# A change to a kernel

A Trainium2 kernel in raw Bass. Each change is traced through the code before it is run; then its result is given, and at the end why.

## The inputs

From the reference program:

~~~python
D_MODEL = 1024
BATCH = 1
SEQ = 512
DEPTH = 2
N_MIXERS = 2
N_HGRN_LAYERS = (DEPTH + 1) // 2
N_DSA_LAYERS = DEPTH // 2
HGRN_EXPAND = 128
HGRN_HEADS = D_MODEL // HGRN_EXPAND
HGRN_DK = HGRN_EXPAND
HGRN_DV = D_MODEL // HGRN_HEADS
HGRN_CHUNK = 32
ATT_HEADS = 16
ATT_HEAD_DIM = D_MODEL // ATT_HEADS
ATT_KV_HEADS = 2
ATT_GROUP = ATT_HEADS // ATT_KV_HEADS
IDX_HEADS = 8
IDX_HEAD_DIM = 64
TOPK_MAX = 256
Q_BLOCK = 128
DSA_SPLITS = (ATT_HEADS * ATT_HEAD_DIM, ATT_KV_HEADS * ATT_HEAD_DIM, ATT_KV_HEADS * ATT_HEAD_DIM,
              IDX_HEADS * IDX_HEAD_DIM, IDX_HEAD_DIM, IDX_HEADS)
DSA_IN_WIDTH = sum(DSA_SPLITS)
REL_BUCKETS = 32
REL_MAX_DIST = 128
D_FF = 2816
CONV_WIDTH = 3
EPS = 1e-6
NEG_BIG = -1e30
TINY = 1e-30
N_MIXERS_2 = 3
GRID_W = 64
N_HEADS = 16
HEAD_DIM = D_MODEL // N_HEADS
N_KV_HEADS = 4
ROPE_THETA = 10000.0
HY_ORDER = 2
HY_EMB_DIM = 33
HY_FILTER_WIDTH = 64
HY_FAST_DECAY = 0.3
HY_SLOW_DECAY = 1.5
HY_TARGET = 1e-2
S5_GROUP = 16
def setup_inputs(seed=0):
    out = dict(first_inputs(seed))
    for name, value in second_inputs(seed + 1).items():
        if name != "x":
            out[name + "_2"] = value
    return out
def setup_inputs(seed=0):
    import zlib
    import numpy as np
    out = dict(_drawn_inputs(seed))
    spreads = {}
    factors = {'rel_bias': 4.501,
     'ffn_conv_b': 3.834,
     'norm1_g_2': 4.652,
     'norm2_g_2': 6.547,
     'final_g_2': 2.957,
     'attn_q_gain_2': 8.0,
     'attn_k_gain_2': 8.0,
     'hy_conv_b_2': 4.749,
     'hy_f_b1_2': 4.105,
     'hy_f_b2_2': 3.017,
     'hy_f_freq_2': 8.0,
     'ffn_conv_b_2': 8.0}
    for name, (base, spread) in spreads.items():
        noise = np.random.default_rng([zlib.crc32(name.encode()), seed]).standard_normal(out[name].shape)
        drawn = base * np.exp(spread * noise) if base else spread * noise
        out[name] = __import__('jax').numpy.asarray(drawn.astype(out[name].dtype))
    for name, factor in factors.items():
        out[name] = (out[name] * factor).astype(out[name].dtype)
    return out
~~~

## The kernel

This version passes the check below. Parts that the changes do not touch are left out, as marked.

~~~python
import math
from contextlib import ExitStack
import numpy as np
import concourse.bass as bass
from concourse import mybir
F = mybir.dt.float32
R = mybir.dt.float32r
ALU = mybir.AluOpType
ACTF = mybir.ActivationFunctionType
AX_X = mybir.AxisListType.X
MUL, ADD, SUB = ALU.mult, ALU.add, ALU.subtract
L = 512
# ... lines 13 to 24 left out
GROUPS = ((0, 4), (4, 8), (8, 11))
ACT_RING = 10
NE, NADA = 4, 7
STAT, OTHER, OB, HB = 7, 3, 3, 7
OBANK = 5
LEVEL_BANKS = (2, 4, 5, 6)
ORDER = [0, 1, 2, 3, None, 4, 5, 6, 7, 8]
LAG = 2
FFN_R = (2, 6, 11, 15)
UNITS = {"dsa": [(j, tt, 128 * (tt + 1)) for j in range(8) for tt in range(4)],
         "attn": [(j, tt, L) for j in range(8) for tt in range(4)]}
# ... lines 36 to 41 stand in the diff
    return 2 * (u % 2) + e
def turn_bank(u, e):
    return (4, 6, 7)[(2 * u + e) % 3]
def level_slot(h, n):
    return (9 * h + n) % NE
def level_before(h, n):
    k = 9 * h + n - NE
    return divmod(k, 9) if k >= 0 else None
def level_bank(h, n):
    return LEVEL_BANKS[(10 * h + ORDER.index(n)) % 4]
ADA = {0: (0, 0, 6), 1: (0, 6, 6), 2: (1, 0, 12)}
ADA_SLOTS = 24
# ... lines 54 to 71 left out
def shape_constants():
# ... lines 73 to 103 left out
    tl = np.linspace(0.0, 1.0, L, dtype=f32)
# ... lines 105 to 107 left out
    z = np.concatenate([tl[:, None], np.cos(a2), -np.sin(a2)], axis=1).astype(f32)
    c["zT"] = z[order].T
    deltas = np.abs(np.linspace(math.log(1e-2) / 1.5, math.log(1e-2) / 0.3, D, dtype=f32))
    decay = np.exp(-tl[:, None] * deltas[None, :]).astype(f32)
# ... lines 112 to 122 left out
    def then_inc(self, sem, by):
        return self
# ... lines 125 to 149 left out
    def tensor_tensor(self):
        return self.e.tensor_tensor if self.e else nothing
# ... lines 152 to 155 left out
    def scalar_tensor_tensor(self):
        return self.e.scalar_tensor_tensor if self.e else nothing
# ... lines 158 to 198 left out
def stream_plan(A):
# ... lines 200 to 203 left out
    def w(key, *parts):
# ... lines 205 to 208 left out
        items.append(dict(key=key, parts=placed, kt=parts[0].shape[1], n=at, i=len(items)))
# ... lines 210 to 212 left out
    def ffn(stage, up, down):
# ... lines 214 to 232 left out
    ffn("ffn0", A["ffn_w_up"][0], A["ffn_w_down"][0])
# ... lines 234 to 244 left out
    ffn("ffn1", A["ffn_w_up"][1], A["ffn_w_down"][1])
# ... lines 246 to 251 left out
    ffn("ffn2", A["ffn_w_up_2"][0], A["ffn_w_down_2"][0])
# ... lines 253 to 258 left out
    ffn("ffn3", A["ffn_w_up_2"][1], A["ffn_w_down_2"][1])
    first_after = next(it["i"] for it in items if it["key"] == ("hy", "out", 0))
    total = 0
    for it in items:
# ... lines 263 to 269 left out
def build(nc, A, out):
    ctx = ExitStack()
    with ctx:
# ... lines 273 to 276 left out
        banks8 = ctx.enter_context(nc.psum_tensor("ps", [128, 8, 512], F))
        ps = [banks8[:, b, :] for b in range(8)]
# ... lines 279 to 296 left out
        mod = sb([128, 96])
# ... lines 298 to 300 left out
        scratch = nc.dram_tensor("bias_by_distance", (16, 128, 640), F, kind="Internal")
# ... lines 302 to 304 left out
        with ExitStack() as st:
            H = Memory()
# ... lines 307 to 320 left out
        with ExitStack() as st:
            S = Memory()
# ... lines 323 to 368 left out
        def w_views(it):
            n = it["kt"] * it["n"]
# ... lines 371 to 404 left out
        def taps(dst, src, offset):
            found = []
            for tap in range(3):
                sh = tap - offset
                if sh < 0:
                    found.append((tap, dst[:, -sh:L], src[:, 0:L + sh]))
                elif sh > 0:
                    found.append((tap, dst[:, 0:L - sh], src[:, sh:L]))
# ... lines 413 to 425 left out
        def pe_program(pe):
            mark, at, end = signals.mark, signals.at, signals.end
            freed = [None] * 8
            def wait_bank(b):
                for event in freed[b] or ():
                    pe.wait_ge(*at(*event))
# ... lines 432 to 434 left out
            def product(o, pairs, first, last, **kw):
                for i, ((ah, al), (bh, bl)) in enumerate(pairs):
                    f, l = first and i == 0, last and i == len(pairs) - 1
                    pe.matmul(o, al, bh, start=f, stop=False, **kw)
                    pe.matmul(o, ah, bl, start=False, stop=False, **kw)
                    m = pe.matmul(o, ah, bh, start=False, stop=l, **kw)
                return m
# ... lines 442 to 444 left out
            def project(sem, key, banks, done, then, tile=None, ready=None, rows=None, cols=(0, 1)):
# ... lines 446 to 448 left out
                rows = rows or range(it["kt"])
                wait_weights(key)
                if rows[0] == 0:
                    for j in cols:
                        wait_bank(banks[j])
                for k in rows:
                    for event in ready(k):
                        pe.wait_ge(*at(*event))
                    for j in cols:
                        bk = banks[j]
                        c = slice(128 * j, 128 * j + 128)
                        last = k == it["kt"] - 1
                        m = product(ps[bk][:, :], [((a[:, k, c], b[:, k, c]), tile(k))], k == 0, last)
# ... lines 462 to 468 stand in the diff
                wait_weights(key)
                c = slice(128 * j, 128 * j + 128)
                for k in rows:
# ... lines 472 to 478 stand in the diff
                wait_weights(key)
                c = slice(128 * tt, 128 * tt + 128)
                for k in range(NT):
                    for event in ready(k):
                        pe.wait_ge(*at(*event))
                    m = product(o, [((hh[:, k, c], hl[:, k, c]), (a[:, k, c0:c0 + n], b[:, k, c0:c0 + n]))], k == 0, k == NT - 1)
                return m
            def sums(bank, squares, first, last, of=range(4)):
                for tt in of:
                    m = pe.matmul(ps[bank][32 * tt:32 * tt + 32, 0:128], ones[:, 0:32], squares[:, 128 * tt:128 * tt + 128],
# ... lines 489 to 497 left out
            def normalise(stage, i):
                spread(0, i, (stage,))
                for b in FB:
                    freed[b] = [("t", stage, 7)]
            def spread_half(stage, i, half):
                blocks = (2 * half, 2 * half + 1)
                spread(0, i, (stage, half), blocks)
                for tt in blocks:
                    freed[FB[tt]] = [("t", stage, half, 7)]
            def squared_half(r, half):
                for j in (6, 7):
                    pe.wait_ge(*at("sq", r, 0, j, half))
                    sums(STAT, sq[j % 2], False, j == NT - 1, (2 * half, 2 * half + 1)).then_inc(
                        *mark("pe_stat", ("sq_used", r, 0, j, half), *([("stat", r, half)] if j == NT - 1 else [])))
            def halved_end(sem, r, key, banks, ready, tile, squared):
                kt = items[key]["kt"]
                stage, i = NEXT[r]
                for j in range(2):
                    b = banks[1][j]
                    wait_bank(b)
                    project_half(key, j, 0, b, range(kt), ready, tile).then_inc(*mark(sem, ("res", r, 6 + j, 0)))
                    freed[b] = [("x", r, 6 + j, 0)]
# ... lines 520 to 536 stand in the diff
                                  skip_group_check=True)
                return m
            def token_squared(j):
                if j is None:
                    wait_bank(STAT)
                    pe.wait_ge(*at("acc", LAST, 0, 3))
                else:
                    pe.wait_ge(*at("sq", LAST, 0, j))
                token_sums(sq[0 if j == 4 else 1], j is None, False, range(4)).then_inc(*mark("pe_stat", ("sq_used", LAST, 0, j)))
            def token_squares(half, j):
                pe.wait_ge(*at("sq", LAST, 0, j, half))
                token_sums(sq[j - 6], False, j == NT - 1, (2 * half, 2 * half + 1)).then_inc(
                    *mark("pe_stat", ("sq_used", LAST, 0, j, half), *([("stat", LAST, half)] if j == NT - 1 else [])))
            def turned(tt, part):
                half, b = tt // 2, TURNED[tt % 2][part]
                wait_bank(b)
                for i in range(4):
                    j = 4 * part + i
                    pe.wait_ge(*(at("xg", j) if j < 6 else at("xg", j, half)))
                    m = pe.transpose(ps[b][:, 128 * i:128 * i + 128], xg[:, j, 128 * tt:128 * tt + 128], ident[:, :])
                m.then_inc(*mark("pe_end", ("out_turned", tt, part)))
                freed[b] = [("out", tt, part)]
            def last_end(sem, key, banks, ready, tile):
                kt = items[key]["kt"]
                for j in range(2):
                    b = banks[1][j]
                    wait_bank(b)
                    project_half(key, j, 0, b, range(kt), ready, tile).then_inc(*mark(sem, ("res", LAST, 6 + j, 0)))
                    freed[b] = [("x", LAST, 6 + j, 0)]
# ... lines 566 to 569 left out
                for j in range(2):
                    b, part = banks[0][j], (kt - 2, kt // 2)[j]
                    wait_bank(b)
                    project_half(key, j, 1, b, range(part), ready, tile)
# ... lines 574 to 578 left out
                        turned(1, 1)
                    project_half(key, j, 1, b, range(part, kt), ready, tile).then_inc(
                        *mark(sem, ("res", LAST, 6 + j, 1), *([("used", key)] if j else [])))
                pe.wait_ge(*at("rms", "final2", 0))
                token_squares(1, 6)
                turned(2, 0)
                turned(3, 0)
                token_squares(1, 7)
                turned(2, 1)
                turned(3, 1)
            def halved_start(sem, r, keys, banks, done, then):
                stage, i = NEXT[r]
                ready = lambda half, k: [("h", stage, half, k, "hi"), ("h", stage, half, k, "lo")]
                for n in range(2):
                    for b in banks[n]:
                        wait_bank(b)
                for k in range(NT):
                    for n in range(2):
                        for j in range(2):
                            project_half(keys[n], j, 0, banks[n][j], (k,), lambda k: ready(0, k))
                    if k == 2:
                        squared_half(r, 1)
                    elif k == 5:
                        spread_half(stage, i, 1)
                for n in range(2):
                    for k in range(NT):
                        for j in range(2):
                            m = project_half(keys[n], j, 1, banks[n][j], (k,), lambda k: ready(1, k))
                            if k == NT - 1:
                                m.then_inc(*mark(sem, done[n][j], *([("used", keys[n])] if j else [])))
                                freed[banks[n][j]] = then[n][j]
            def residual(sem, r, keys, banks, ready, tile=None, stats=True, gain=False, amid=None, late=None):
# ... lines 611 to 619 left out
                for n in range(4):
# ... lines 621 to 624 left out
                    if amid and n == 0:
                        rows, between = amid
                        project(sem, keys[n], banks[n % 2], names, then, tile=tile, ready=ready, rows=range(rows))
                        between()
                        project(sem, keys[n], banks[n % 2], names, then, tile=tile, ready=ready, rows=range(rows, NT))
                    elif r in NEXT and n == 3:
                        halved_end(sem, r, keys[n], banks, ready, tile, squared)
                    elif r == LAST and n == 3:
                        last_end(sem, keys[n], banks, ready, tile)
                    elif stats and n == 3:
                        project(sem, keys[n], banks[n % 2], names, then, tile=tile, ready=ready, cols=(0,))
                        squared(4)
                        squared(5)
                        project(sem, keys[n], banks[n % 2], names, then, tile=tile, ready=ready, cols=(1,))
                    else:
                        project(sem, keys[n], banks[n % 2], names, then, tile=tile, ready=ready)
                        if r == LAST and n == 2:
# ... lines 642 to 644 left out
                if stats and r != LAST and r not in NEXT:
                    squared(6)
                    squared(7)
            def begin():
                pe.wait_ge(*at("onehot"))
                pe.wait_ge(*at("rel_bias"))
                for i in range(2):
                    pe.matmul(ps[5 + i][0:16, 0:320], relb[:, :], oh[:, 320 * i:320 * i + 320], start=True, stop=True).then_inc(
                        *mark("pe_begin", ("bias_mm", i)))
                    freed[5 + i] = [("bias", i)]
                pe.wait_ge(*at("ones"))
                pe.wait_ge(*at("ident"))
                for j in range(NT + 2):
# ... lines 658 to 669 left out
                    freed[b] = [("x", 0, j)]
            def hgrn():
                kw = dict(skip_group_check=True)
                ready = lambda k: [("h", "hgrn", k, "hi"), ("h", "hgrn", k, "lo")]
                for c in range(4):
# ... lines 675 to 679 left out
                    for k in range(NT):
                        for event in ready(k):
                            pe.wait_ge(*at(*event))
                        for tt in range(4):
                            t = slice(128 * tt, 128 * tt + 128)
                            m = product(ps[tt][:, 0:256], [((hh[:, k, t], hl[:, k, t]), (a[:, k, :], b[:, k, :]))], k == 0, k == NT - 1)
                            if k == NT - 1:
                                m.then_inc(*mark("pe_hgrn", ("i_mm", c, tt), *([("used", key)] if tt == 3 else [])))
                                freed[tt] = [("i", c, tt)]
# ... lines 689 to 691 left out
                def head(h, rows):
                    project("pe_hgrn", ("hgrn", "fq", h), (0, 1), [("f_mm", h), ("q_mm", h)], [[("k_raw", h)], [("q", h)]], ready=ready, rows=rows)
                def scores(h, n, bk):
# ... lines 695 to 715 left out
                    freed[bk] = [("collect", h, n)]
                def values(h):
# ... lines 718 to 735 left out
                    freed[OB] = [("o", h)]
                def head_sums(h):
# ... lines 738 to 740 left out
                    freed[HB] = [("rms", "head", h)]
                def head_spread(h):
# ... lines 743 to 745 left out
                    freed[HB] = [("m", h)]
# ... lines 747 to 763 left out
            def ffn(n):
                stage, sem = f"ffn{n}", "pe_ffn"
# ... lines 766 to 768 left out
                def ada_finish(upto):
                    blocks = ADA[n][2]
                    for b in range(done[0], upto):
                        if b < blocks - 1:
                            wait_bank(ada_bank(n, b))
                            freed[ada_bank(n, b)] = [("ada_turned", n, b)]
# ... lines 775 to 794 left out
                def ada_last():
                    ada_finish(ADA[n][2])
                    freed[6] = [("ada_turned", n, ADA[n][2] - 1)]
                for gi, (p0, p1) in enumerate(GROUPS):
                    for p in range(p0, p1):
                        if p == 0:
                            halved_start(sem, r0 - 1, [(stage, part, 0) for part in ("gate", "up")], ((0, 1), (2, 3)),
                                         [[(f"{part}_mm", n, i) for i in range(2)] for part in ("gate", "up")],
                                         [[[(part, n, i)] for i in range(2)] for part in ("gate", "up")])
# ... lines 804 to 817 left out
            def attend(stage, logits, value, M):
                units = UNITS[stage]
                n, sem = len(units), f"pe_{stage}"
                def turn(u):
                    keys = units[u][2]
                    for e in range(2):
# ... lines 824 to 830 left out
                        freed[b] = [("pt", stage, u, e)]
                def values_of(u):
# ... lines 833 to 835 left out
                    elif tt == 0:
                        for part in ("hi", "lo"):
                            pe.wait_ge(*at("h", f"{stage}_o", j - 1, part))
# ... lines 839 to 846 left out
                def values(j):
                    if j:
                        for part in ("hi", "lo"):
                            pe.wait_ge(*at("h", f"{stage}_o", j - 1, part))
# ... lines 851 to 1136 left out
        def act_program(act):
# ... lines 1138 to 1154 left out
            def rms(dst, bank, n, done, name):
                act.wait_ge(*at(*done))
                act.activation(dst, ps[bank][:, 0:dst.shape[1]], ACTF.Sqrt, bias=eps[:, 0:1], scale=1024.0 / n).then_inc(
# ... lines 1158 to 1170 left out
            def rms_half(r, half):
# ... lines 1172 to 1174 left out
                act.activation(rb[i][p, 0:128], ps[STAT][p, 0:128], ACTF.Sqrt, bias=eps[p, 0:1], scale=1024.0 / D).then_inc(
# ... lines 1176 to 1194 left out
            def squares_half(r, j, half):
                hs = HALVES[half]
                act.wait_ge(*at("x", r, j, half))
                act.wait_ge(*at("sq_used", r, 0, j - 2))
                act.activation(sq[j % 2][:, hs], x[:, j, hs], ACTF.Square).then_inc(*mark("act_sq", ("sq", r, 0, j, half)))
            def squares(r, j, gain):
                if j == 4:
                    act.activation(warm[:, :], eps[:, :], ACTF.Sqrt).then_inc(*mark("act_stat"))
                for i in ((0, 1) if gain else (0,)):
# ... lines 1204 to 1212 left out
                    act.activation(dst[:, :], x[:, j, :], ACTF.Square, scale=g).then_inc(*mark("act_sq", ("sq", r, i, j)))
            def last_end():
                for half in range(2):
# ... lines 1216 to 1220 left out
                    act.wait_ge(*at("stat", LAST, half))
                    act.activation(root[:, 2 * half:2 * half + 2], ps[STAT][:, 2 * half:2 * half + 2], ACTF.Sqrt, bias=eps[:, 0:1], scale=1024.0 / D).then_inc(
# ... lines 1223 to 1225 left out
            def rows(tt):
                act.wait_ge(*at("inverse", "final2", tt // 2))
                act.wait_ge(*at("out_turned", tt, 0))
                act.activation(ot[:, tt, 0:512], ps[TURNED[tt % 2][0]][:, :], ACTF.Copy, scale=root[:, tt:tt + 1]).then_inc(*mark("act_end", ("out", tt, 0)))
# ... lines 1230 to 1256 left out
            def hgrn():
# ... lines 1258 to 1272 left out
                def head_inputs(h):
# ... lines 1274 to 1280 left out
                    act.activation(H.K[i][:, :], ps[0][:, :], ACTF.Sigmoid, scale=-1.0).then_inc(*mark("act_hgrn", ("k_raw", h)))
# ... lines 1282 to 1286 left out
                    act.activation(H.P[i][:, :], H.P[i][:, :], ACTF.Identity, bias=lbt[:, 2, h:h + 1], scale=lbt[:, 3, h:h + 1]).then_inc(
                        *mark("act_hgrn", ("f", h)))
                    act.activation(H.K[i][:, :], H.K[i][:, :], ACTF.Copy, scale=lbt[:, 3, h:h + 1]).then_inc(*mark("act_hgrn", ("k", h)))
                def head_rms(h):
                    rms(rb[0][:, 128 * (h % 2):128 * (h % 2) + 128], HB, 128, ("o2_sum", h), ("head", h))
                def head_diagonal(h):
# ... lines 1293 to 1296 left out
                    for tt in range(4):
                        act.activation(rb[1][:, 128 * tt:128 * tt + 128], rb[0][:, 128 * (h % 2):128 * (h % 2) + 128], ACTF.Copy,
                                       scale=block_of[:, tt:tt + 1]).then_inc(*mark("act_stat", ("diagonal", h)))
# ... lines 1300 to 1303 left out
                def collect(h, n):
                    act.wait_ge(*at("scores", h, n))
                    if n < 7:
                        act.wait_ge(*at("collect", h, None))
                        bl = 1 << n
                        o, src = (t.rearrange("p (t q) -> p t q", t=4) for t in (H.S[h % 2][:, :], ps[level_bank(h, n)]))
                        for s in range(0, 128, 2 * bl):
                            act.copy(o[s:s + bl, :, s + bl:s + 2 * bl], src[s:s + bl, :, s + bl:s + 2 * bl]).then_inc(
# ... lines 1312 to 1315 left out
                    dst, src = (H.SO[:, 0:512], slice(0, 512)) if n == 8 else (H.SO[:, 512:768], slice(0, 256))
                    act.copy(dst, ps[level_bank(h, n)][:, src]).then_inc(*mark("act_hgrn", ("collect", h, n)))
                head_inputs(0)
                ahead(("hgrn", "fq", 0))
                for h in range(8):
# ... lines 1321 to 1345 left out
                    act.activation(ht[i][:, :], ps[OB][:, :], ACTF.Copy, scale=v("gate_norm")).then_inc(*mark("act_hgrn", ("o", h)))
# ... lines 1347 to 1366 left out
            def ffn(n, before):
# ... lines 1368 to 1372 left out
                def conv(cv, tile, b, dst, name):
                    wt, bias = cv
                    act.activation(dst[:, :], ps[b][:, :], ACTF.Identity, bias=bias(tile), scale=wt(offset, tile)).then_inc(
# ... lines 1376 to 1439 left out
            def dsa(before):
                fence(before)
                def load_bias(j):
                    for h in (2 * j, 2 * j + 1):
                        src = bass.AP(tensor=scratch, offset=128 * 640 * h + 127, ap=[[639, 128], [1, 512]])
                        if j >= 2:
                            act.wait_ge(*at("logits_read", "dsa", 4 * (j - 2) + 3, h % 2))
                        act.dma_start(S.T[h % 4][:, :], src).then_inc(*mark(f"ld_T{h % 4}", ("T", h), by=16))
# ... lines 1448 to 1479 left out
                for c in range(4):
                    for i in range(2):
                        j, b = 2 * c + i, ((0, 1) if c % 2 else (2, 3))[i]
                        act.wait_ge(*at("dq_mm", j))
                        act.activation(S.q[:, j, :], ps[b][:, :], ACTF.Copy, scale=0.125).then_inc(*mark("act_dsa", ("dq", j)))
                    ahead(("dsa", "q", c))
                def soften(u, e):
# ... lines 1487 to 1491 left out
                    act.activation(P, P, ACTF.Exp, bias=S.nm[:, c:c + 1], scale=1.0, accum_out=S.sm[:, c:c + 1]).then_inc(
# ... lines 1493 to 1496 left out
            def end_and_modulated():
                rms(rb[0][:, 0:128], STAT, D, ("stat", 8, 0), ("final",))
                act.wait_ge(*at("mean", "attn"))
                act.activation(rb[1][:, 0:128], rb[1][:, 0:128], ACTF.Sqrt, bias=eps[:, 0:1], scale=1024.0 * 1024.0 / D).then_inc(
                    *mark("act_stat", ("rms", "attn")))
                shifted("attn", 0, ("ffn1", "down", len(GROUPS) - 1, 3))
            def attention(before):
                fence(before)
                waiting = []
                def rotate(n, b, gain):
# ... lines 1507 to 1510 left out
                    act.activation(T.qg[i][:, :], ps[b][:, :], ACTF.Copy, scale=gain).then_inc(*mark("act_attn", ("rot_g", n)))
# ... lines 1512 to 1514 left out
                def turn(new, banks, gain):
# ... lines 1516 to 1518 left out
                    for i, n in enumerate(new):
                        rotate(n, banks[i], gain)
# ... lines 1521 to 1532 left out
                def soften(u, e):
# ... lines 1534 to 1536 left out
                    act.activation(T.P[c][:, :], ps[logit_bank(u, e)][:, :], ACTF.Exp, bias=T.nm[:, c:c + 1], scale=T.rq[:, q:q + 1],
# ... lines 1538 to 1542 left out
            def hyena(before):
# ... lines 1544 to 1560 left out
                def tokens(i):
                    for half in range(2):
# ... lines 1563 to 1567 left out
                        src = ps[token_bank(i, half)][:, :].rearrange("p (t c) -> p t c", t=2)
                        act.copy(sdz(i, 2)[:, 2 * half:2 * half + 2], src).then_inc(*mark("act_hy", ("z", i, half)))
                def skip(i):
                    o, cq = divmod(i, 4)
                    for ct in range(2):
# ... lines 1573 to 1576 left out
                        act.activation(Y.tv[ct][:, :], Y.u[:, j, :], ACTF.Copy, scale=v("skip", 8 * o + j)).then_inc(*mark("act_hy", ("skip", i, ct)))
# ... lines 1578 to 1581 left out
                for c in range(12):
                    for i in range(2):
                        t, b = 2 * c + i, ((2, 3), (0, 1))[c % 2][i]
                        act.wait_ge(*at("u_mm", t))
                        act.activation(Y.u[:, t, :], ps[b][:, :], ACTF.Identity, bias=v("hy_cb", t), scale=v("hy_cw", 24 + t)).then_inc(
# ... lines 1587 to 1630 left out
            ffn(0, "hgrn")
# ... lines 1632 to 1634 left out
            ffn(1, "dsa")
# ... lines 1636 to 1638 left out
            ffn(2, "attn")
# ... lines 1640 to 1642 left out
            ffn(3, "hy")
        def dve_program(dve):
# ... lines 1645 to 1650 left out
            def split_low(number):
# ... lines 1652 to 1654 left out
                n, w = it["kt"] * it["n"], it["w"]
# ... lines 1656 to 1661 left out
            def low(dst, src, high, sem, name):
                dve.wait_ge(*at(*name, "hi"))
                dve.tensor_tensor(dst, src, high.bitcast(F), SUB).then_inc(*mark(sem, (*name, "lo")))
# ... lines 1665 to 1669 left out
            def shifted(stage, r, gain, shift, then=None, within=None):
                dve.wait_ge(*at("spread", stage))
                for j in range(NT + 1):
# ... lines 1673 to 1677 left out
                    if j:
# ... lines 1679 to 1682 left out
                            m = dve.tensor_tensor(hl[:, k, :], t[:, :], high, SUB)
                        else:
                            m = dve.scalar_tensor_tensor(hl[:, k, :], t[:, :], mod[:, shift + k:shift + k + 1], high, ADD, SUB)
                        m.then_inc(*mark("dve_h", ("h", stage, k, "lo")))
                        if k == 1 and within:
                            within()
                if then:
                    ahead(then)
            def normalise(stage, i, r, gain, shift=None, then=None, within=None):
                inverse(rb[i][:, 0:128], (stage,))
                shifted(stage, r, gain, shift, then, within)
# ... lines 1694 to 1706 stand in the diff
                inverse(rb[i][0:64, 0:128], (stage, 0))
                added(r, 6, 1)
                for half, hs in enumerate(HALVES):
                    own = banks8[:, FB[2 * half]:FB[2 * half] + 2, 0:128]
                    pieces = lambda t: t.rearrange("p (t q) -> p t q", t=2)
                    dve.wait_ge(*at("spread", stage, half))
                    for j in range(NT + 1):
                        if j < NT:
                            dve.wait_ge(*(at("x", r, j) if j < 6 else at("x", r, j, half)))
                            if j >= 2:
                                dve.wait_ge(*at("h", stage, half, j - 2, "lo"))
                            dve.scalar_tensor_tensor(pieces(ht[j % 2][:, hs]), pieces(x[:, j, hs]), gain(j), own, MUL, MUL).then_inc(
                                *mark("dve_h", ("t", stage, half, j)))
                        if j:
                            k = j - 1
                            dve.wait_ge(*at("h", stage, half, k, "hi"))
                            t, high = ht[k % 2][:, hs], hh[:, k, hs].bitcast(F)
                            if shift is None:
                                m = dve.tensor_tensor(hl[:, k, hs], t, high, SUB)
                            else:
                                m = dve.scalar_tensor_tensor(hl[:, k, hs], t, mod[:, shift + k:shift + k + 1], high, ADD, SUB)
# ... lines 1728 to 1733 left out
            def modulated(r, layer, gain, first, then):
                stage, base = NEXT[r][0], 48 * layer + 8 * first
                dve.wait_ge(*at("mod", 2 if layer else 1, ADA[2 if layer else 1][2] - 1))
                dve.tensor_scalar(g1c[:, :], mod[:, base + 8:base + 16], 1.0, None, ADD).then_inc(*step("g1", stage, 0))
# ... lines 1738 to 1741 left out
            def accumulate(r, j, gain):
                for i in ((0, 1) if gain else (0,)):
# ... lines 1744 to 1747 left out
                    dve.tensor_tensor(total[:, :], total[:, :], one[:, :], ADD).then_inc(*mark("dve_acc", ("acc", r, i, j)))
            def gained(j, hs, name):
                dve.wait_ge(*at("x", *((LAST, j) if len(name) == 2 else (LAST, *name[1:]))))
                dve.tensor_scalar(xg[:, j, hs], x[:, j, hs], v("final2", j), 32.0, MUL, MUL).then_inc(*mark("dve_x", name))
            def last_end():
                for half in range(2):
                    for j in (6, 7):
                        if half and j == 7:
                            rows(0)
                            rows(1)
                        added(LAST, j, half)
                        gained(j, HALVES[half], ("xg", j, half))
                    inverse(root[:, 2 * half:2 * half + 2], ("final2", half))
                rows(2)
                rows(3)
            def rows(tt):
# ... lines 1764 to 1766 left out
            def residual(r, banks, keys, scale=None, stats=True, gain=False, late=None):
                ended[r] = banks, scale
                for n in range(4):
                    if r in NEXT and n == 3:
# ... lines 1771 to 1773 left out
                    if r == LAST and n == 3:
                        last_end()
                        break
                    for i in range(2):
                        j, b = 2 * n + i, banks[n % 2][i]
                        dve.wait_ge(*at("res", r, j))
                        dve.wait_ge(*at("x", r - 1, j))
                        if scale is None:
                            m = dve.tensor_tensor(x[:, j, :], x[:, j, :], ps[b][:, :], ADD)
                        else:
                            m = dve.scalar_tensor_tensor(x[:, j, :], ps[b][:, :], mod[:, scale + j:scale + j + 1], x[:, j, :], MUL, ADD)
# ... lines 1785 to 1787 left out
                        if r == LAST:
# ... lines 1789 to 1802 left out
                    dve.tensor_copy(x[:, j, :], ps[j % 4][:, :]).then_inc(*mark("dve_x", ("x", 0, j)))
                split_low(0)
            def hgrn():
# ... lines 1806 to 1815 left out
                dve.tensor_scalar(lbt[:, 3, :], lbt[:, 2, :], -1.0, 1.0, MUL, ADD).then_inc(*mark("dve_hgrn", ("lb", 5)))
# ... lines 1817 to 1841 left out
                def collect(h, n):
# ... lines 1843 to 1847 left out
                    src = ps[level_bank(h, n)][:, :].rearrange("p (t q) -> p t q", t=4)
                    dve.wait_ge(*at("scores", h, n))
                    if n == 0:
# ... lines 1851 to 1853 left out
                        m = dve.tensor_tensor(o, src, mask, MUL)
                    else:
                        dve.wait_ge(*at("collect", h, 3 if n is None else n - 1))
                        m = dve.copy_predicated(o, mask.bitcast(mybir.dt.uint32), src)
# ... lines 1858 to 1893 left out
            def ffn(n, before):
                stage = f"ffn{n}"
                convs0, convs1, offset = conv_weights(n)
                r0, slot = FFN_R[n], 0
                scale = None if n < 2 else scale_of(stage)
                fence(before)
                def conv(cv, tile, b, dst, name):
                    dve.wait_ge(*at(name + "_0", n, tile))
                    found = taps(dst, ps[b], offset)
                    for k, (tap, o, i) in enumerate(found):
                        last = k == len(found) - 1
                        dve.scalar_tensor_tensor(o, i, cv[0](tap, tile), o, MUL, ADD).then_inc(
# ... lines 1906 to 1908 left out
                def ada_end(b):
# ... lines 1910 to 1914 left out
                    dve.tensor_tensor(mod[:, c0:c0 + 4], t.rearrange("p (c i) -> p c i", i=32)[:, :, 0], v("ada_b", c0, 4), ADD).then_inc(
                        *mark("dve_ada", ("mod", n, b)))
# ... lines 1917 to 1919 left out
                def ada(slot):
                    if n not in ADA:
                        return
                    for k in ada_steps(n, slot):
# ... lines 1924 to 1926 left out
                        if f == 0:
                            if b >= 2:
                                ada_end(b - 2)
                                dve.wait_ge(*at("mod", n, b - 2))
                            dve.wait_ge(*at("cact"))
                            m = dve.tensor_scalar(a, w[:, :], cact[:, 0:1], None, MUL)
                        else:
                            dve.wait_ge(*at("ada", n, k - 1))
                            m = dve.scalar_tensor_tensor(a, w[:, :], cact[:, f:f + 1], a, MUL, ADD)
                        m.then_inc(*mark("dve_ada", ("ada", n, k)))
                for gi, (p0, p1) in enumerate(GROUPS):
                    for p in range(p0, p1):
# ... lines 1939 to 1963 left out
                        if gi and p == p0:
                            residual(r0 + gi - 1, ((0, 1), (4, 5)), [(stage, "down", gi - 1, j) for j in range(4)], scale, stats=False)
# ... lines 1966 to 1999 left out
            def dsa(before):
# ... lines 2001 to 2008 left out
                for tt in range(1, 4):
                    keys, o = 128 * (tt + 1), S.sel[tt]
                    for h in range(8):
                        dve.wait_ge(*at("relu", n))
                        src = S.relu[n % 2][:, 0:keys]
# ... lines 2014 to 2035 left out
                def soften(u):
# ... lines 2037 to 2039 left out
                    for e in range(2):
                        dve.wait_ge(*at("T", 2 * j + e))
                        dve.tensor_tensor_reduce(S.P[c + e][:, 0:keys], ps[logit_bank(u, e)][:, 0:keys],
                                                 S.T[(2 * j + e) % 4][:, 384 - 128 * tt:512], 1.0, -3e38, ADD, ALU.max, S.mx[:, c + e:c + e + 1]).then_inc(
# ... lines 2044 to 2049 left out
            def end_and_modulated():
                dve.wait_ge(*at("mod", 0, ADA[0][2] - 1))
                dve.tensor_scalar(g1c[:, :], mod[:, 8:16], 1.0, None, ADD).then_inc(*step("g1", "attn", 0))
# ... lines 2053 to 2072 left out
            def attention(before):
                fence(before)
                waiting = dict(middle=[], end=[])
                def rotate_middle(n):
# ... lines 2077 to 2096 left out
                    if n < 4:
                        dve.tensor_tensor(T.t2[i][:, :], T.t2[i][:, :], T.qg[i][:, :], ADD).then_inc(*mark("dve_attn", ("rot_t", n)))
                    else:
                        dve.tensor_tensor(T.q[:, n - 4, :], T.t2[i][:, :], T.qg[i][:, :], ADD).then_inc(*mark("dve_attn", ("rot_t", n), ("rot", n)))
# ... lines 2101 to 2137 left out
            def hyena(before):
# ... lines 2139 to 2143 left out
                def sine(n, bias):
                    rows = (64, 128)[n]
                    t, k = (Y.F2[0:rows, c:c + L] for c in (1024, 1536))
                    dve.wait_ge(*at("a_mm", n))
                    dve.tensor_scalar(t, ps[4][0:rows, :], bias, v("freq")[0:rows], ADD, MUL).then_inc(*mark("dve_hy", ("a_read", n)))
                    dve.wait_ge(*at("a_read", n))
                    dve.tensor_scalar(k, t, 1.0 / (2 * math.pi), MAGIC, MUL, ADD).then_inc(*step("turns", n, 0))
                    dve.wait_ge(*at("turns", n, 0))
                    dve.tensor_scalar(k, k, -MAGIC, None, ADD).then_inc(*step("turns", n, 1))
                    for c, cst in enumerate((C1, C2, C3)):
                        dve.wait_ge(*at("turns", n, c + 1))
                        dve.scalar_tensor_tensor(t, k, -cst, t, MUL, ADD).then_inc(*step("turns", n, c + 2))
# ... lines 2156 to 2175 left out
                def sizes(i):
# ... lines 2177 to 2179 left out
                    dve.tensor_tensor(Y.sizes[:, 0:2], Y.sizes[:, 0:2], Y.sizes[:, 2:4], ADD).then_inc(*mark("dve_hy", ("sizes", i)))
# ... lines 2181 to 2186 left out
                def transform(name, i, ft, dst):
# ... lines 2188 to 2196 left out
                    dve.tensor_tensor(dst[:, 0:2, :].rearrange("p a c -> p (a c)"), e[:, :], ps[bB][:, :], ADD).then_inc(*step(name, "sum", i, ft))
                    dve.tensor_tensor(dst[:, 2, :], e[:, 0:256], ps[bB][:, 0:256], SUB).then_inc(*step(name, "cos", i, ft))
                    dve.tensor_tensor(dst[:, 3, :], ps[bB][:, 256:512], e[:, 256:512], SUB).then_inc(*mark("dve_hy", (name, i, ft, "all")))
                def invert(i):
                    o, cq = divmod(i, 4)
                    for ct in range(2):
# ... lines 2203 to 2208 left out
                        dve.scalar_tensor_tensor(tw, ps[b][:, :].rearrange("p (two t) -> p two t", two=2), Y.inv[:, c:c + 1], tw, MUL, ADD).then_inc(
# ... lines 2210 to 2215 left out
                def products(i, ft):
# ... lines 2217 to 2231 left out
                    dve.tensor_tensor(Y.Yv[:, 1], Av[:, :, 1, :], Xv[:, :, 0, :], ADD).then_inc(*mark("dve_hy", ("yt_sin", i, ft)))
                def folded(i, ft):
# ... lines 2234 to 2237 left out
                    dve.tensor_tensor(UV[:, 0], Y.Yv[:, :, 0, :], Y.Yv[:, :, 1, :], ADD).then_inc(*mark("dve_hy", ("uv", i, ft, 0)))
                    dve.tensor_tensor(UV[:, 1], Y.Yv[:, :, 0, :], Y.Yv[:, :, 1, :], SUB).then_inc(*mark("dve_hy", ("folded", i, ft)))
                for c in range(12):
                    for i in range(2):
                        t, b = 2 * c + i, ((2, 3), (0, 1))[c % 2][i]
                        dve.wait_ge(*at("u_0", t))
                        dve.scalar_tensor_tensor(Y.u[:, t, 1:L], ps[b][:, 0:L - 1], v("hy_cw", t), Y.u[:, t, 1:L], MUL, ADD).then_inc(
                            *mark("dve_hy", ("u_1", t)))
                        dve.wait_ge(*at("u_1", t))
                        dve.scalar_tensor_tensor(Y.u[:, t, 0:L - 1], ps[b][:, 1:L], v("hy_cw", 48 + t), Y.u[:, t, 0:L - 1], MUL, ADD).then_inc(
# ... lines 2248 to 2315 left out
        def pool_program(pool):
# ... lines 2317 to 2320 left out
            def low(dst, src, high, sem, name):
                pool.wait_ge(*at(*name, "hi"))
                pool.tensor_tensor(dst, src, high.bitcast(F), SUB).then_inc(*mark(sem, (*name, "lo")))
# ... lines 2324 to 2342 left out
            def ffn(n, before):
                fence(before)
                end("pool", f"ffn{n}")
            def scale(stage, M):
# ... lines 2347 to 2381 left out
        def sp_program(sp):
# ... lines 2383 to 2386 left out
            def load(name, dst, src):
                sp.dma_start(dst, src).then_inc(*mark(f"ld_{name}", (name,), by=16))
# ... lines 2389 to 2452 left out
            for tt in range(4):
                for part in range(2):
                    c = 512 * part
                    sp.wait_ge(*at("out", tt, part))
                    sp.dma_start(out[0, 128 * tt:128 * tt + 128, c:c + 512], ot[:, tt, c:c + 512]).then_inc(*mark("st_out", ("stored", tt, part), by=16))
# ... lines 2458 to 2519 left out
~~~

## The check

Each version is built for the chip and then run in the instruction-level simulator with its race detector on. The run must end, and the outputs must be finite and agree with the reference within bounds. A version can fail by a data race, a semaphore race, a deadlock, NaN or inf, wrong values, a read of memory that it has not written, or a refusal by the build. The simulator fills memory that was never written with NaN and refuses most reads of bytes that still belong to an earlier tile.

## Change 1, to the kernel above

~~~diff
--- before.py
+++ after.py
@@ -36,6 +36,7 @@
 ALAG = 3
 NEXT = {1: ("ffn0", 1), 4: ("dsa", 0), 5: ("ffn1", 1), 10: ("ffn2", 0), 13: ("hy", 1), 14: ("ffn3", 0)}
 HALVES = [slice(0, 256), slice(256, 512)]
+SECOND = 6
 LAST, TURNED = 17, ((2, 3), (6, 4))
 BY_UNIT = {"dsa": False, "attn": True}
 def logit_bank(u, e):
@@ -462,7 +463,7 @@
                         if last:
                             m.then_inc(*mark(sem, done[j], *([("used", key)] if j == 1 else [])))
                             freed[bk] = then[j]
-            def project_half(key, j, half, bank, rows, ready, tile=None):
+            def project_half(key, j, half, bank, rows, ready, tile=None, at_=None):
                 it, hs = items[key], HALVES[half]
                 a, b = w_views(it)
                 tile = tile or (lambda k: (hh[:, k, :], hl[:, k, :]))
@@ -472,7 +473,7 @@
                     for event in ready(k):
                         pe.wait_ge(*at(*event))
                     th, tl = tile(k)
-                    m = product(ps[bank][:, hs], [((a[:, k, c], b[:, k, c]), (th[:, hs], tl[:, hs]))], k == 0, k == it["kt"] - 1)
+                    m = product(ps[bank][:, at_ or hs], [((a[:, k, c], b[:, k, c]), (th[:, hs], tl[:, hs]))], k == 0, k == it["kt"] - 1)
                 return m
             def project_tokens(key, c0, n, o, tt, ready):
                 a, b = w_views(items[key])
@@ -520,17 +521,17 @@
                     if j == 0:
                         squared(4)
                         squared(5)
+                wait_bank(SECOND)
                 for j in range(2):
-                    b, part = banks[0][j], (kt - 2, kt // 2)[j]
-                    wait_bank(b)
-                    project_half(key, j, 1, b, range(part), ready, tile)
+                    part = (kt - 2, kt // 2)[j]
+                    project_half(key, j, 1, SECOND, range(part), ready, tile, at_=HALVES[j])
                     if j == 0:
                         squared_half(r, 0)
                     else:
                         spread_half(stage, i, 0)
-                    project_half(key, j, 1, b, range(part, kt), ready, tile).then_inc(
+                    project_half(key, j, 1, SECOND, range(part, kt), ready, tile, at_=HALVES[j]).then_inc(
                         *mark(sem, ("res", r, 6 + j, 1), *([("used", key)] if j else [])))
-                    freed[b] = [("x", r, 6 + j, 1)]
+                freed[SECOND] = [("x", r, 7, 1)]
             def token_sums(squares, first, last, of):
                 for tt in of:
                     m = pe.matmul(ps[STAT][:, tt:tt + 1], squares[:, 128 * tt:128 * tt + 128], ones[:, 0:1], start=first and tt == 0, stop=last,
@@ -1694,13 +1695,17 @@
             ended = {}
             def added(r, j, half):
                 banks, scale = ended[r]
-                hs, b = HALVES[half], banks[1 - half][j - 6]
+                hs = HALVES[half]
+                if r == LAST:
+                    src = ps[banks[1 - half][j - 6]][:, hs]
+                else:
+                    src = ps[SECOND][:, HALVES[j - 6]] if half else ps[banks[1][j - 6]][:, hs]
                 dve.wait_ge(*at("res", r, j, half))
                 dve.wait_ge(*at("x", r - 1, j))
                 if scale is None:
-                    m = dve.tensor_tensor(x[:, j, hs], x[:, j, hs], ps[b][:, hs], ADD)
+                    m = dve.tensor_tensor(x[:, j, hs], x[:, j, hs], src, ADD)
                 else:
-                    m = dve.scalar_tensor_tensor(x[:, j, hs], ps[b][:, hs], mod[:, scale + j:scale + j + 1], x[:, j, hs], MUL, ADD)
+                    m = dve.scalar_tensor_tensor(x[:, j, hs], src, mod[:, scale + j:scale + j + 1], x[:, j, hs], MUL, ADD)
                 m.then_inc(*mark("dve_x", ("x", r, j, half), *([("x", r, j)] if half else [])))
             def normalise_halves(r, gain, shift, then):
                 stage, i = NEXT[r]
~~~

### Trace

1. The diff, hunk by hunk.
 - Constant `SECOND = 6`: a fixed PSUM bank number.
 - `project_half` gains `at_`, a column slice for the output. The moving operand still uses `hs`.
 - The product writes `ps[bank][:, at_ or hs]`.
 - `halved_end`: the second token half of tiles 6 and 7 leaves banks `banks[0][0]` and `banks[0][1]`. Both go to bank 6, tile 6 in columns 0:256 and tile 7 in columns 256:512. One `wait_bank(SECOND)` stands before the loop, and one `freed[SECOND] = [("x", r, 7, 1)]` after it.
 - `added` on the Vector engine: for `r != LAST` and half 1 it reads `ps[6][:, HALVES[j - 6]]`. Half 0 still reads `banks[1][j - 6]`, and `LAST` keeps its old address.

2. Shapes and addresses. For j=0, half=1, the moving operand is `th[:, 256:512]`, 256 columns, and the output is `ps[6][:, 0:256]`, also 256 columns. For j=1 the output is `ps[6][:, 256:512]`. Each is 1 KiB per partition of one 2 KiB bank. In `added`, tile 6 reads `HALVES[0]` and tile 7 reads `HALVES[1]`, while `x[:, j, hs]` stays at tokens 256:512. Writer and reader name the same columns. The Vector engine may read PSUM, and there is one PSUM tensor input, so the operands are legal.

3. For `r == LAST`, does the address still agree with `last_end`? Its half 1 projection writes `banks[0][j]` with `at_=None`, hence columns 256:512. `added` takes `ps[banks[0][j - 6]][:, 256:512]`. These agree.

4. Accumulation flags. Could tile 7's `start=True` wipe tile 6's running sum? The Trainium skill's PSUM page says a `first_mm` clears the bits, not the data, over the whole bank on the quadrants written. Tile 6's matmuls run rows `range(kt - 2)` and then `range(kt - 2, kt)`, all before j=1 begins. With kt=8 these are rows 0 to 5, then 6 and 7. Matmuls complete in program order, so tile 6's group is finished when tile 7's flag arrives. Its data remains. The values are therefore safe from the flag. Between the two parts, `squared_half(r, 0)` writes bank 7, so it clears nothing in bank 6.

5. For tile 7, rows are `range(kt // 2)` and then the rest, that is 0 to 3 and 4 to 7 with kt=8. Between them `spread_half(stage, i, 0)` writes banks FB[0] and FB[1]. The value of `FB` is in omitted lines, so its disjointness from bank 6 cannot be settled from those. No verdict rests on it.

6. Who held bank 6 before? `wait_bank(SECOND)` waits on the last `freed[6]` entry, such as `ada_turned` in the FFNs or a stage's own reader. The tracking is by bank, so an earlier reader recorded there is waited for. Whether any such event sits behind `halved_end` in another engine's queue depends on lines left out.

7. Release of bank 6. The next user waits for `("x", r, 7, 1)`. Does that also cover tile 6's read? `added(r, 6, 1)` stands early in `normalise_halves`, and the Vector queue is strict FIFO with both marks on `dve_x`. The call for tile 7 is in omitted lines. Tile 7's residual cannot sensibly precede tile 6's in that order, but this is not needed below.

8. Now the interval between tile 6's completion and tile 7's writes. The final tile 6 matmul increments `("res", r, 6, 1)`. The next loop trip on the Tensor engine is `project_half(key, 1, 1, SECOND, range(0, 4), ready, tile, at_=HALVES[1])`. Its waits are `wait_weights(key)` and `ready(k)`, both already satisfied by the half 0 products of the same key and rows. The removed `wait_bank(b)` named a separate bank. No printed wait on `("x", r, 6, 1)` stands here.

9. On the Vector engine, `normalise_halves` does `inverse(rb[i][0:64, 0:128], (stage, 0))` and then `added(r, 6, 1)`. That waits for `("res", r, 6, 1)` and `("x", r - 1, 6)`, then reads `ps[6][:, 0:256]` on all 128 partitions. At that moment the Tensor engine is free to write `ps[6][:, 256:512]` on all 128 partitions. Does anything order the two?
 - The wait on `("res", r, 6, 1)` orders the read after tile 6's writes only.
 - `spread_half(stage, i, 0)` comes after tile 7's first rows have been issued. What it consumes is the inverse, which the Vector engine produces before `added(r, 6, 1)`, so it does not imply the read either.
 - `freed[SECOND]` is assigned after the loop, so it protects only later users.
 Nothing orders them.

10. Do disjoint columns excuse it? The PSUM page of the Trainium skill says that a Tensor write and a Vector read in the same bank and the same 32-partition quadrant collide even at disjoint columns; the hardware does not stall but raises a collision error, and the guard must be by bank and quadrant. Here the bank is 6 for both and all four quadrants are shared. In the old code the read was in `banks[0][0]` and the write in `banks[0][1]`, for example 0 and 1 in the FFNs, so no bank was shared.

11. A middle trip: for r=4, each tile 7 row issues three matmuls of 256 columns, and the Vector read starts once tile 6's semaphore is met. It falls beside row 0 or shortly after. The same pattern occurs at r=1, 5, 10, 13 and 14, so the first exposure is r=1. The half 0 banks 4 and 5 (or their counterpart) remain separate and are ordered by `("res", r, 6 + j, 0)`.

12. Weighing. Columns, flags and the LAST path close. The values would be right if no collision occurred. The unseen orderings of bank 6's earlier users are a smaller risk of a hang. The unordered pair in bank 6, a Tensor write of tile 7 against a Vector read of tile 6, follows from the printed lines at every `NEXT` residual and is met first at r=1. The forecast is a PSUM bank conflict, reported as a data race.

Verdict before the run: it fails with a data race (chance of passing: 7 in 100).

### Result

The version failed with a data race.

~~~text
PsumBankConflict: PSUM bank conflict (core 0): DVE READ(ps) and the earlier PE WRITE(ps) both use PSUM bank 6, partitions 0-31, and nothing orders them: the earlier instruction is PE instruction #1666 and engine DVE is only synchronized with PE instructions through #1654.
Prior Instruction I-11529 :  PE Matmult out=[dt.float32@ps_set+3328:[[4096, 128], [1, 256]]] in=[dt.float32r@sb5_set+1792:[[4096, 128], [1, 256]], dt.float32r@sb8_set+896:[[2048, 128], [1, 128]]] start_tensor_calc=False stop_tensor_calc=False tile_size=(128, 128) tile_position=(0, 0) 
Current Instruction I-4615 : DVE TensorTensor wait:S[pe_hgrn]>=73 out=[dt.float32@sb1_set+3328:[[4096, 128], [1, 256]]] in=[dt.float32@sb1_set+3328:[[4096, 128], [1, 256]], dt.float32@ps_set+3072:[[4096, 128], [1, 256]]] op=AluOpType.add  update:S[dve_x]++1
~~~

## Trying a fix

Step 9 found it. DVE's read at 3072 is tile 6 in bank 6; PE's write at 3328 is tile 7. DVE is synchronized through #1654; #1666 is twelve matmuls on, row 3's last. Tile 7 must wait for `("x", r, 6, 1)`.

~~~diff
--- before.py
+++ after.py
@@ -522,7 +522,7 @@
                         squared(4)
                         squared(5)
-                wait_bank(SECOND)
                 for j in range(2):
                     part = (kt - 2, kt // 2)[j]
+                    wait_bank(SECOND)
                     project_half(key, j, 1, SECOND, range(part), ready, tile, at_=HALVES[j])
                     if j == 0:
@@ -532,5 +532,5 @@
                     project_half(key, j, 1, SECOND, range(part, kt), ready, tile, at_=HALVES[j]).then_inc(
                         *mark(sem, ("res", r, 6 + j, 1), *([("used", key)] if j else [])))
-                freed[SECOND] = [("x", r, 7, 1)]
+                    freed[SECOND] = [("x", r, 6 + j, 1)]
             def token_sums(squares, first, last, of):
                 for tt in of:
~~~

Tile 7's first matmul now waits for tile 6's add, and later users wait for tile 7's. No cycle appears: `added(r, 6, 1)` needs the inverse, fed by the already issued `squared_half(r, 0)`, and tile 6's completed product. `spread_half` already needs that inverse. The remaining risk is an unprinted user of bank 6, above all `FB[0]` or `FB[1]`, which would break into an open sum; the change's choice of bank makes that unlikely. Chance of passing: 82 in 100.

The patched version passed the check.

The pass confirms that waiting for tile 6's add before tile 7's first product closes the conflict and brings no deadlock in the simulator; the patched version was not run on a chip. It cures the fault and keeps the shared bank, giving up the overlap of tile 7's first rows with the inverse and tile 6's add. "Tile 7 must wait" is too strict: with both tiles in bank 6, a read of tile 6 held until after tile 7's last product would be ordered too; that was not tried. `spread_half`'s need of the inverse and the likely place of `FB` rest on left-out lines.

## Why change 1 failed

The deciding rule is in the message and in the Trainium skill's PSUM page: two engines that use one bank and quadrant with nothing ordering them can collide even at disjoint columns. Before the change, `banks[0][j]` gave each tile a bank of its own, with its own `wait_bank(b)` and `freed[b]`. A chip would raise `PSUM_COLLISION` and could return wrong reads whenever the accesses coincide.

The trace in hindsight. The forecast was right, for the right cause. Steps 8 to 10 decided it.

Step 11 is false for r=1 in "It falls beside row 0 or shortly after": the write in the message is row 3, the twelfth matmul of tile 7, and `inverse(rb[i][0:64, 0:128], (stage, 0))` precedes the read. Its first exposure at r=1 agrees with `pe_hgrn` in the message.

Steps 5, 6 and 7 left `FB`, the earlier users of bank 6 and tile 7's `added` call open because lines were left out, and said so. The conflict does not settle those doubts. The patched version still puts both tiles in bank 6, and its pass shows that none of the three makes that version fail the check.

To carry over. When two results that were in separate PSUM banks are packed into one, check whether two engines can access that bank in the same quadrant with nothing ordering them, two reads included; disjoint columns do not help, and the guard must cover the bank and quadrant.
